# A change to a kernel

A Trainium2 kernel in Tile for eight cores. Each change is traced through the code before it is run; then its result is given, and at the end why.

## The inputs

From the reference program:

~~~python
D_MODEL = 1024
BATCH = 1
SEQ = 512
DEPTH = 2
CHUNK = 64
Q_BLOCK = 128
EPS = 1e-6
NEG = -1e30
H_A = 8
DA_NOPE = 64
DA_ROPE = 32
DA_V = 64
Q_LORA = 256
KV_LORA = 128
ROPE_THETA = 10000.0
H_B = 8
DH_B = 64
B_LEFT_CHUNKS = 8
REL_CLIP_B = 256
H_C = 4
DH_C = 64
H_D = 8
KV_D = 2
DH_D = 64
SWA_WINDOW = 128
D_LEFT_CHUNKS = SWA_WINDOW // CHUNK - 1
N_BUCKETS = 32
T5_MAX_DIST = 1024
N_BRANCH = 4
BRANCH_W = 512
N_EXPERTS = 64
TOP_K = 6
D_EXPERT = 256
D_SHARED = 256
ROUTED_SCALE = 2.5
MOE_BLOCK = 128
kernel_name = "hybrid_chunk_causal_mla_diff_swa_moe"
_drawn_inputs = setup_float32
def setup_float32(seed: int = 0) -> dict:
    key = jax.random.key(0)
    ks = jax.random.split(key, 32)
    L, D = DEPTH, D_MODEL
    f32 = jnp.float32
    def nrm(k, shape, scale):
        return jax.random.normal(k, shape, f32) * scale
    def gain(k, shape):
        return 1.0 + 0.02 * jax.random.normal(k, shape, f32)
    in_cols = sum(_in_sizes())
    return {
        "x": nrm(ks[0], (BATCH, SEQ, D), 1.0),
        "c": nrm(ks[1], (BATCH, D), 1.0),
        "ada_w": nrm(ks[2], (L, D, 6 * D), 0.5 * D ** -0.5),
        "ada_b": nrm(ks[3], (L, 6 * D), 0.02),
        "norm_mix_g": gain(ks[4], (L, D)),
        "norm_ffn_g": gain(ks[5], (L, D)),
        "w_in": nrm(ks[6], (L, D, in_cols), D ** -0.5),
        "q_norm_g": gain(ks[7], (L, Q_LORA)),
        "w_q_up": nrm(ks[8], (L, Q_LORA, H_A * (DA_NOPE + DA_ROPE)), Q_LORA ** -0.5),
        "kv_norm_g": gain(ks[9], (L, KV_LORA)),
        "w_kv_up": nrm(ks[10], (L, KV_LORA, H_A * (DA_NOPE + DA_V)), KV_LORA ** -0.5),
        "rel_bias_b": nrm(ks[11], (L, H_B, CHUNK + REL_CLIP_B), 0.2),
        "diff_lambda": nrm(ks[12], (L, 4, DH_C), 0.1),
        "diff_subln_g": gain(ks[13], (L, 2 * DH_C)),
        "sinks_d": nrm(ks[14], (L, H_D), 0.5),
        "t5_table": nrm(ks[15], (N_BUCKETS, H_C + H_D), 0.2),
        "w_branch": nrm(ks[16], (L, N_BRANCH, BRANCH_W, D), BRANCH_W ** -0.5),
        "w_out": nrm(ks[17], (L, D, D), D ** -0.5),
        "router_w": nrm(ks[18], (L, D, N_EXPERTS), D ** -0.5),
        "router_bias": nrm(ks[19], (L, N_EXPERTS), 0.01),
        "w_shared_gu": nrm(ks[20], (L, D, 2 * D_SHARED), D ** -0.5),
        "w_shared_down": nrm(ks[21], (L, D_SHARED, D), D_SHARED ** -0.5),
        "w_exp_gu": nrm(ks[22], (L, N_EXPERTS, D, 2 * D_EXPERT), D ** -0.5),
        "w_exp_down": nrm(ks[23], (L, N_EXPERTS, D_EXPERT, D), D_EXPERT ** -0.5),
        "final_norm_g": gain(ks[24], (D,)),
    }
def setup_float32(seed=0):
    import zlib
    import numpy as np
    out = dict(_drawn_inputs(seed))
    spreads = {}
    factors = {'q_norm_g': 7.285, 'kv_norm_g': 3.164, 'sinks_d': 8.0, 'final_norm_g': 2.87}
    for name, (base, spread) in spreads.items():
        noise = np.random.default_rng([zlib.crc32(name.encode()), seed]).standard_normal(out[name].shape)
        drawn = base * np.exp(spread * noise) if base else spread * noise
        out[name] = __import__('jax').numpy.asarray(drawn.astype(out[name].dtype))
    for name, factor in factors.items():
        out[name] = (out[name] * factor).astype(out[name].dtype)
    return out
def setup_inputs():
    return {k: jnp.asarray(v).astype(jnp.bfloat16) for k, v in setup_float32(0).items()}
~~~

## The kernel

This version passes the check below. Parts that the changes do not touch are left out, as marked.

~~~python
import math
import numpy as np
import ml_dtypes
import concourse.bass as bass
from concourse import mybir
BF = mybir.dt.bfloat16
HF = mybir.dt.float16
F32 = mybir.dt.float32
I32 = mybir.dt.int32
ACT = mybir.ActivationFunctionType
ALU = mybir.AluOpType
AX = mybir.AxisListType
GROUPS = [list(range(8))]
P = 128
KT = 8
# ... lines 16 to 76 left out
def kernel(tc, ins, outs):
# ... lines 78 to 80 left out
    pid = nc.partition_id()
# ... lines 82 to 85 left out
    with ExitStack() as es:
# ... lines 87 to 89 left out
        wp = es.enter_context(tc.sbuf_pool(name="wp", bufs=1))
        wexp = es.enter_context(tc.sbuf_pool(name="wexp", bufs=4))
        act = es.enter_context(tc.sbuf_pool(name="act", bufs=1))
        big = es.enter_context(tc.sbuf_pool(name="big", bufs=7))
        sm = es.enter_context(tc.sbuf_pool(name="sm", bufs=4))
# ... lines 95 to 98 left out
        def mm(p, l, r, start, stop, **k):
            nc.tensor.matmul(p, l, r, start=start, stop=stop, **k)
        def psa(name="mm"):
            return psA.tile([P, 512], F32, name=name, tag="mm")
        def pst(dtype=HF, name="tp"):
            return psT.tile([P, 1024 if dtype == HF else 512], dtype, name=name, tag="t")
        def big8(name, dtype=HF):
            return big.tile([P, 4096], dtype, name=name, tag="big8")
        def pso(name="o"):
            return psO.tile([P, 512], F32, name=name, tag="o")
        def ctile(key, shape, dtype, src=None, eng=None):
# ... lines 110 to 139 left out
        def load_ada(l):
            ts = []
            src = ins["ada_w"][l].rearrange("(k p) n -> p k n", p=P)
# ... lines 143 to 158 left out
        identh = ldc(nc.gpsimd, "identh", [P, P], HF)
# ... lines 160 to 174 left out
        def win_b(t, l):
            win_seg(t, l, 672, pair * 128 + 1952, 128)
            win_seg(t, l, 800, pair * 128 + 2464, 128)
            win_seg(t, l, 928, pid * 64 + 1440, 64)
            win_seg(t, l, 992, quad * 64 + 4128, 64)
            win_seg(t, l, 1056, pair * 128 + 2976, 128)
        def win_c(t, l):
            for n in (2, 3, 0, 1):
                win_seg(t, l, 1184 + 128 * n, pid * P + (4256 + 1024 * n), 128)
        def win_tile():
            return wp.tile([P, KT, 1696], BF, name="win", tag="win")
        win = win_tile()
        win_a(win, 0)
        onesh = cst.tile([P, P], HF, name="onesh")
        nc.vector.memset(onesh[:], 1.0)
        onesD = cst.tile([P, P], F32, name="onesD")
        nc.vector.memset(onesD[:], 1.0 / 1024)
        def rsqrt(dst, ms, p, n):
            it = sm.tile([P, 64], I32, name="rs_i", tag="rs_i", bufs=2)
            ta = sm.tile([P, 64], F32, name="rs_t", tag="rs_t", bufs=2)
            iv, tv = it[0:p, 0:n], ta[0:p, 0:n]
            nc.vector.tensor_scalar(iv, ms.bitcast(I32), 1, None, ALU.arith_shift_right)
            nc.vector.tensor_scalar(dst.bitcast(I32), iv, -1, 0x5F3759DF, ALU.mult, ALU.add)
            for _ in range(2):
                nc.vector.tensor_tensor(tv, dst, dst, ALU.mult)
                nc.vector.scalar_tensor_tensor(tv, tv, -0.5, ms, ALU.mult, ALU.mult)
                nc.vector.scalar_tensor_tensor(dst, tv, 1.5, dst, ALU.add, ALU.mult)
        xT = act.tile([P, KT, 64], F32, name="xT", tag="xT")
        pt = pst(BF, name="ptx")
        for k in range(KT):
            nc.tensor.transpose(pt[:, k * 64:k * 64 + 64], xtok[:, k * P:k * P + P], ident[0:64, 0:64])
        nc.vector.tensor_copy(xT[:].rearrange("p k t -> p (k t)"), pt[:])
        sh3 = [P, KT, 64]
        for i in range(2):
            pp = psa("f5")
            mm(pp[0:12, 0:384], t5t[:], onehot[:, 384 * i:384 * i + 384], True, True)
            nc.scalar.copy(fsb[:, 384 * i:384 * i + 384], pp[0:12, 0:384])
        F5 = dr.tile([12, 768], BF, name="F5")
        nc.sync.dma_start(out=F5[:], in_=fsb)
        fbs = []
        for l in range(2):
            nc.vector.tensor_copy(rows[l][:, 384:640], rows[l][:, 383:384].to_broadcast([1, 256]))
            fb = dr.tile([1, 640], BF, name=f"fb{l}")
            nc.sync.dma_start(out=fb[:], in_=rows[l])
            fbs.append(fb)
# ... lines 220 to 223 left out
        nc.scalar.activation(th[:], cf[:], ACT.Tanh, scale=0.5)
        nc.vector.scalar_tensor_tensor(th[:], th[:], 1.0, cf[:], ALU.add, ALU.mult)
        nc.vector.tensor_scalar(th[:], th[:], 0.5, None, ALU.mult)
        chl = cst.tile([P, KT, 2], BF, name="chl")
# ... lines 228 to 231 left out
        def do_ada(l, ada_t):
            pm = pso("pmod")
# ... lines 234 to 240 left out
        def ada_exchange(l, mod):
            allm = cst.tile([P, KT, 6], F32, name=f"allm{l}")
            with tc.collective(replica_groups=GROUPS, shared_outs=[allm[:]], sems=1) as cc:
                inc = cc.remote_dma_broadcast_einops(allm[:], mod[:], remote_sem=cc.sems[0], repeat="R p f -> S p R f")
                cc.wait_inc(cc.sems[0], inc, acquire=[allm[:]])
            part = allm[:].rearrange("p r s -> p (r s)").rearrange("p (j k) -> p j k", j=6)
            res = []
            for j, g in ((0, vget(gmix[l])), (3, vget(gffn[l]))):
                G = cst.tile([P, KT], F32, name=f"G{l}_{j}")
                nc.vector.scalar_tensor_tensor(G[:], part[:, j + 1, :], 1.0, g[:], ALU.add, ALU.mult)
                res.append((G, part[:, j, :]))
            g1h = cst.tile([P, KT], F32, name=f"g1h{l}")
            nc.vector.tensor_scalar(g1h[:], part[:, 2, :], 0.5, None, ALU.mult)
            return res, g1h, part[:, 5, :]
        mods = [None, None]
# ... lines 256 to 281 stand in the diff
                inc = cc.remote_dma_broadcast_einops(hall, ho[:, 0], remote_sem=cc.sems[0], repeat="R p k t -> S p k R t")
                cc.wait_inc(cc.sems[0], inc, acquire=[hall])
            nc.vector.tensor_tensor(ho[:, 1], hf[:], ho[:, 0], ALU.subtract)
            return hbuf.rearrange("p (k t) -> p k t", k=KT), ho
        def softmax(pS, W):
            negm = sm.tile([P, 1], F32, name="negm", tag="negm", bufs=8)
            nc.vector.tensor_reduce(negm[:], pS[:, 0:W], axis=AX.X, op=ALU.max, negate=True)
            pr = sm.tile([P, 512], HF, name="prob", tag="prob", bufs=3) if W <= 512 else None
            s = sm.tile([P, 1], F32, name="sum", tag="sum", bufs=8)
            nc.scalar.activation(pr[:, 0:min(W, 512)], pS[:, 0:W], ACT.Exp, bias=negm[:], accum_out=s[:])
            ri = sm.tile([P, 1], F32, name="ri", tag="ri", bufs=8)
            nc.vector.reciprocal(ri[:], s[:])
            return pr, ri
        def transposeP(pr, nb):
            pp = pst(name="ptp")
            for j in range(nb):
                nc.tensor.transpose(pp[:, j * P:j * P + P], pr[:, j * P:j * P + P], identh[:])
            PT = sm.tile([P, 512], HF, name="PT", tag="PT", bufs=3)
            nc.vector.tensor_copy(PT[:, 0:nb * P], pp[:, 0:nb * P])
            return PT
        def load_small1(l, W):
            wqu = wp.tile([P, 2, P], BF, name="wqu", tag="wqu")
            qs = ins["w_q_up"][l].rearrange("(k p) n -> p k n", p=P)
            if l:
                gate(wqu[0:1, 0, 0:1])
            nc.sync.dma_start(out=wqu[:, :, 0:96], in_=qs[:, :, bass.ds(pid * 96, 96)])
            nc.sync.dma_start(out=wqu[:, :, 96:112], in_=qs[:, :, bass.ds(pid * 96 + 80, 16)])
            nc.sync.dma_start(out=wqu[:, :, 112:128], in_=qs[:, :, bass.ds(pid * 96 + 64, 16)])
            wkvu = wp.tile([P, P], BF, name="wkvu", tag="wkvu")
            nc.sync.dma_start(out=wkvu[:], in_=ins["w_kv_up"][l][:, bass.ds(pid * P, P)])
            gqb = wp.tile([P, 3], BF, name="gqb", tag="gqb")
            nc.sync.dma_start(out=gqb[:, 0:2], in_=ins["q_norm_g"][l].rearrange("(k p) -> p k", p=P), allow_slow_non_contiguous=True)
            nc.sync.dma_start(out=gqb[:, 2:3], in_=ins["kv_norm_g"][l].rearrange("(k p) -> p k", p=P), allow_slow_non_contiguous=True)
            W.update(wqu=wqu, wkvu=wkvu, gqb=gqb)
        W0 = {}
        load_small1(0, W0)
        def toep(dst, src_row, start, n):
            base = src_row[:, bass.ds(start, n)] if not isinstance(start, int) else src_row[:, start:start + n]
            ap = bass.AP(tensor=base.tensor, offset=base.offset, ap=[[1, P], [1, n]], runtime_checks=base.runtime_checks)
            nc.sync.dma_start(out=dst, in_=ap)
        diag = ldc(nc.sync, "diag", [P, P], BF)
        maskd = ldc(nc.sync, "maskd", [P, 256], BF)
        nc.sync.dma_start(out=maskc, in_=C["maskc"][:][bass.ds(half, 1)].rearrange("a p n -> (a p) n"))
        toep(w2[:, 768:1024], F5[bass.ds(pid + 4, 1), :], 128, 256)
        toep(w2[:, 0:256], F5[bass.ds(pair, 1), :], half * 128, 256)
        toep(w2[:, 256:768], F5[bass.ds(pair, 1), :], (1 - half) * 128, 512)
        for l in range(2):
            toep(w2b[l], fbs[l][0:1, :], 0, 512)
        biasD = [cst.tile([P, 257], BF, name=f"biasD{l}") for l in range(2)]
        for l in range(2):
            nc.sync.dma_start(out=biasD[l][:, 256:257], in_=ins["sinks_d"][l:l + 1, bass.ds(pid, 1)].partition_broadcast(P).rearrange("p a b -> p (a b)"), allow_slow_non_contiguous=True)
            nc.sync.dma_start(out=lts[l], in_=ins["diff_lambda"][l:l + 1].rearrange("a s d -> a (s d)").partition_broadcast(P).rearrange("p a b -> p (a b)"), allow_slow_non_contiguous=True)
        sgl = [vload(nc.sync, ins["diff_subln_g"][l].rearrange("(p a) -> p a", a=1), 1, f"sg{l}") for l in range(2)]
        ropeq = ldc(nc.sync, "ropeq", [P, 512], F32)
        win_c(win, 0)
        def bias_setup():
            biasC = cst.tile([P, 768], BF, name="biasC")
# ... lines 339 to 343 left out
            for l in range(2):
                lam_init = 0.8 - 0.6 * math.exp(-0.3 * l)
                b = cst.tile([P, 512], BF, name=f"biasB{l}")
                nc.vector.tensor_copy(b[:], w2b[l][:, ::-1])
                nc.vector.tensor_tensor(b[:, 384:512], b[:, 384:512], diag[:], ALU.add)
                biasB.append(b)
# ... lines 350 to 353 left out
                nc.vector.tensor_reduce(ls[:], l2[:], axis=AX.X, op=ALU.add)
                nc.scalar.activation(ls[:], ls[:], ACT.Exp)
                lm = cst.tile([P, 1], F32, name=f"lm{l}")
                nc.vector.tensor_tensor(lm[:], ls[:, 1:2], ls[:, 0:1], ALU.subtract)
                nc.vector.tensor_scalar(lm[:], lm[:], -lam_init, None, ALU.add)
                lamt.append(lm)
                sg = vget(sgl[l])
                nc.vector.tensor_scalar(sg[:], sg[:], 1.0 - lam_init, None, ALU.mult)
                subg.append(sg)
            return biasB, biasC, lamt, subg
        def load_expert(l, e, tiles=None, hold=False):
            t, d = tiles or (wexp.tile([P, KT, 512], BF, name="wgu", tag="wgu", bufs=4), wexp.tile([P, 2, 1024], BF, name="wdn", tag="wdn", bufs=4))
            if hold:
                gate(t[0:1, 0, 0:1])
            src = ins["w_exp_gu"][l, e] if isinstance(e, int) else ins["w_exp_gu"][l][bass.ds(e, 1)].rearrange("a d n -> (a d) n")
            nc.sync.dma_start(out=t[:], in_=src.rearrange("(k p) n -> p k n", p=P))
            src = ins["w_exp_down"][l, e] if isinstance(e, int) else ins["w_exp_down"][l][bass.ds(e, 1)].rearrange("a d n -> (a d) n")
            nc.sync.dma_start(out=d[:], in_=src.rearrange("(k p) n -> p k n", p=P))
            return t, d
        def load_branch(l, W):
            wAB = wp.tile([P, 8, P], BF, name="wAB", tag="wAB")
            wD = wp.tile([P, 8, P], BF, name="wD", tag="wD")
            wC = wp.tile([P, 4, P], BF, name="wC", tag="wC")
            wb = ins["w_branch"][l]
            for dst, n in ((wD[0:64], 3), (wD[64:128], 3), (wAB[0:64], 0), (wAB[64:128], 1)):
                nc.sync.dma_start(out=dst, in_=wb[n].rearrange("(h p) d -> p h d", p=64)[:, :, bass.ds(pid * P, P)])
            nc.sync.dma_start(out=wC[:], in_=wb[2].rearrange("(h p) d -> p h d", p=P)[:, :, bass.ds(pid * P, P)])
            W.update(wAB=wAB, wD=wD, wC=wC)
        def load_moe(l, W):
            wr = wp.tile([P, 8, 64], BF, name="wr", tag="wr")
            nc.sync.dma_start(out=wr[:], in_=ins["router_w"][l].rearrange("(k p) n -> p k n", p=P))
            rbias = wp.tile([64, 64], BF, name="rbias", tag="rbias")
            nc.sync.dma_start(out=rbias[:], in_=ins["router_bias"][l:l + 1].partition_broadcast(64).rearrange("p a b -> p (a b)"))
            wsg = wp.tile([P, 8, 64], BF, name="wsg", tag="wsg")
# ... lines 388 to 395 stand in the diff
            gate(wo[0][0:1, 0, 0:1])
            for i in range(2):
                nc.sync.dma_start(out=wo[i][:], in_=ins["w_out"][l][512 * i:512 * i + 512, :].rearrange("(k p) n -> p k n", p=P))
            return wo
        for l in range(2):
            lam_init = 0.8 - 0.6 * math.exp(-0.3 * l)
            (G1, sh1), (G2, sh2) = mods[l][0]
            g1h, g2 = mods[l][1], mods[l][2]
            W = W0 if l == 0 else Wn
            h, ho = norm(G1, sh1)
            wqu, wkvu, gqb = W["wqu"], W["wkvu"], W["gqb"]
            pa = psa("pa")
            for i in range(2):
                for k in range(KT):
                    mm(pa[0:64, 0:416], ho[:, i, k, :], win[:, k, 0:416], i + k == 0, i == 1 and k == KT - 1)
            junk = act.tile([64, 256], F32, name="junk", tag="m0")
            ss2 = sm.tile([64, 2], F32, name="ss2", tag="ss2")
# ... lines 413 to 416 left out
            r2 = sm.tile([64, 2], F32, name="r2", tag="r2")
            rsqrt(r2[:], ss2[:], 64, 2)
            gq = wp.tile([P, 3], F32, name="gq", tag="gq")
            nc.vector.tensor_copy(gq[:], gqb[:])
            lo = act.tile([64, 512], F32, name="lo", tag="dx")
# ... lines 422 to 424 left out
            kr = sm.tile([64, 2, 32], F32, name="kr", tag="kr", bufs=2)
# ... lines 426 to 430 left out
            def proj(c0, name):
                pp = psa(name)
# ... lines 433 to 436 left out
            def job_bdq():
                pp = proj(416, "pBDq")
                T["BDq"] = act.tile([P, 512], HF, name="BDq", tag="BDq")
                nc.scalar.mul(T["BDq"][:], pp[:], 0.125)
                yield
            def job_bdk():
                pp = proj(544, "pBDk")
                T["BDk"] = act.tile([P, 512], HF, name="BDk", tag="BDk")
                nc.scalar.copy(T["BDk"][:], pp[:])
                yield
            def job_cq():
# ... lines 448 to 450 left out
                nc.scalar.mul(cqf[:], pp[:], 0.125)
                nc.vector.tensor_copy(Cq[:, 0:128], cqf[:, bass.ds(half * 128, 128)])
                nc.vector.tensor_copy(Cq[:, 128:256], cqf[:, bass.ds(384 - half * 128, 128)])
                T["Cq"] = Cq
                yield
            def job_ck():
                pp = proj(800, "pCk")
                T["Ck"] = act.tile([P, 512], HF, name="Ck", tag="Ck")
                nc.scalar.copy(T["Ck"][:], pp[:])
                yield
            def job_v():
                T["v"] = act.tile([P, 4, 256], HF, name="v", tag="v")
                for a in range(4):
                    pv = psa("pv")
                    for k in range(KT):
                        mm(pv[:, 0:256], h[:, k, a * P:a * P + P], win[:, k, 928:1184], k == 0, k == KT - 1)
                    nc.scalar.copy(T["v"][:, a, :], pv[:, 0:256])
                    yield
            def job_lora():
                ptl = psa("ptl")
# ... lines 471 to 491 left out
            def y_exchange(dst, src):
                with tc.collective(replica_groups=GROUPS, shared_outs=[dst], sems=1) as cc:
                    inc = cc.remote_dma_broadcast_einops(dst, src[:], remote_sem=cc.sems[0], repeat="R p f -> S p R f")
                    cc.wait_inc(cc.sems[0], inc, acquire=[dst])
            A = {}
            gt = []
            def job_aprep():
# ... lines 499 to 509 left out
                kA = act.tile([P, 2, 512], HF, name="kA", tag="kA")
# ... lines 511 to 528 left out
            def job_b(i):
                W = 128 * (i + 1)
# ... lines 531 to 536 left out
                PT = transposeP(pr, i + 1)
# ... lines 538 to 546 left out
            def job_d(i):
                pS = psa("sD")
                w0 = 0 if i else 128
                W = 257 - w0
# ... lines 551 to 557 left out
                PT = transposeP(pr, nb)
# ... lines 559 to 569 left out
            def job_c(sl):
                W = 256 if sl == 0 else 512
# ... lines 572 to 584 left out
                PT = transposeP(p0, nb)
# ... lines 586 to 599 left out
                nc.tensor.transpose(pT[:, 0:128], oc[:], identh[:])
                nc.scalar.activation(ys2[:, 256 + sl * P:384 + sl * P], pT[:, 0:128], ACT.Copy, scale=subg[l][:])
            def job_a(i):
                qA, kA, vA = A["q"], A["k"], A["v"]
                W = 128 * (i + 1)
                pS = psa("sA")
                for ii, (a0, b0) in enumerate(((0, 0), (0, 1), (1, 0))):
                    mm(pS[:, 0:W], qA[:, a0, i * P:i * P + P], kA[:, b0, 0:W], ii == 0, False)
                mm(pS[:, W - P:W], ident[:], diag[:], False, True)
                pr, ri = softmax(pS, W)
                nc.vector.tensor_scalar(pr[:, 0:W], pr[:, 0:W], ri[:], None, ALU.mult)
                yield
                PT = transposeP(pr, i + 1)
                yield
                if "poA" not in A:
                    A["poA"], A["nA"] = pso("oA"), 0
                A["nA"] += 1
                po = A["poA"]
                for j in range(i + 1):
                    mm(po[0:64, i * P:i * P + P], vA[:, j * 64:j * 64 + 64], PT[:, j * P:j * P + P], j == 0, j == i)
                if A["nA"] == 4:
                    nc.scalar.copy(ys1[0:64, :], po[0:64, :])
# ... lines 622 to 633 left out
            if l == 0:
                load_branch(0, W)
                ada[1] = load_ada(1)
                iota = ldc(nc.sync, "iota", [P, P], HF)
# ... lines 638 to 640 left out
                gfin = vecs(nc.sync, ins["final_norm_g"][:], "gfin")
            load_moe(l, W)
            wAB, wD, wC = W["wAB"], W["wD"], W["wC"]
            wr, rbias, wsg, wsd = W["wr"], W["rbias"], W["wsg"], W["wsd"]
            experts = []
            if l == 1:
                experts += [load_expert(l, 0), load_expert(l, 1)]
# ... lines 648 to 651 left out
            if l == 0:
                mod1 = do_ada(1, ada[1])
            gC, gD, gA, gB = gt
            pD1, pD2 = psa("brD1"), psa("brD2")
# ... lines 656 to 658 left out
            pC = pso("brC")
# ... lines 660 to 668 left out
            pA, pB = psa("brA"), psa("brB")
            for rr in range(8):
                mm(pA[:], wAB[0:64, rr, :], y1[0:64, rr, :], rr == 0, rr == 7)
                mm(pB[:], wAB[64:128, rr, :], y1[64:128, rr, :], rr == 0, rr == 7)
            nc.vector.scalar_tensor_tensor(m[0][:], gA[:], 1.0, pA[:], ALU.add, ALU.mult)
            nc.vector.tensor_tensor(m[0][:], m[0][:], m[2][:], ALU.add)
            nc.vector.scalar_tensor_tensor(m[1][:], gB[:], 1.0, pB[:], ALU.add, ALU.mult)
            mg = act.tile([P, 512], HF, name="mg", tag="BDq")
            nc.vector.tensor_tensor(mg[:], m[0][:], m[1][:], ALU.add)
            mo = act.tile([P, KT, 64], HF, name="mo", tag="BDk")
# ... lines 679 to 684 stand in the diff
                    mm(px[d // 4][:, (d % 4) * 64:(d % 4) * 64 + 64], wo[k // 4][:, k % 4, d * P:d * P + P], mo[:, k, :], k == 0, k == KT - 1)
            def x_add(p, g):
                for i in range(2):
                    xv = xT[:, 4 * i:4 * i + 4, :]
                    dx = act.tile([P, 4, 64], F32, name="dx", tag="dx")
                    nc.vector.tensor_tensor(dx[:], p[i][:, 0:256].rearrange("p (k t) -> p k t", t=64), g[:, 4 * i:4 * i + 4].unsqueeze(2).to_broadcast([P, 4, 64]), ALU.mult)
                    nc.vector.tensor_tensor(xv, xv, dx[:], ALU.add)
            x_add(px, g1h)
            if l == 0:
                experts.append(load_expert(l, 0, hold=True))
            h2, ho = norm(G2, sh2)
            pl = pso("plog")
            for i in range(2):
                for k in range(KT):
                    mm(pl[0:64, 0:64], ho[:, i, k, :], wr[:, k, :], i + k == 0, i == 1 and k == KT - 1)
            sc = act.tile([64, 64], F32, name="scores", tag="scores")
            nc.scalar.activation(sc[:], pl[0:64, 0:64], ACT.Tanh, scale=0.5)
# ... lines 702 to 704 left out
            t8 = sm.tile([64, 8], F32, name="t8", tag="t8")
            nc.vector.max(out=t8[:], in_=sel[:])
            gates = act.tile([64, 64], F32, name="gates", tag="gates")
            gs = sm.tile([64, 1], F32, name="gs", tag="gs")
# ... lines 709 to 713 left out
            with tc.collective(replica_groups=GROUPS, shared_outs=[gown[:]], sems=1) as cc:
                inc = cc.remote_dma_broadcast_einops(gown[:], gsend[:], remote_sem=cc.sems[0], rearrange="R p (S e) -> S p R e", sizes={"e": 8})
                cc.wait_inc(cc.sems[0], inc, acquire=[gown[:]])
            while len(experts) < 4:
                experts.append(load_expert(l, len(experts), hold=True))
            if l == 0:
                win = win_tile()
                Wn = {}
# ... lines 722 to 741 stand in the diff
            g128 = sm.tile([P, 32], F32, name="g128", tag="g128", bufs=1)
            nc.vector.tensor_copy(g128[:], pgt[:, 0:32])
            mask = sm.tile([P, 32], HF, name="mask", tag="mask", bufs=1)
            nc.vector.tensor_scalar(mask[:], g128[:], 0.0, None, ALU.is_gt)
            mbig = sm.tile([P, 32], F32, name="mbig", tag="mbig", bufs=1)
            nc.vector.tensor_scalar(mbig[:], mask[:], -8192.0, 8192.0, ALU.mult, ALU.add)
            pc = pso("pcum")
            mm(pc[:, 0:32], trih[:], mask[:], True, False, skip_group_check=True)
            for a in range(1, 4):
                mm(pc[:, 8 * a:32], onesh[:], mask[:, 0:32 - 8 * a], False, a == 3, skip_group_check=True)
            pcn = pso("pcnt")
            for a in range(4):
                mm(pcn[:, 0:8], onesh[:], mask[:, 8 * a:8 * a + 8], a == 0, a == 3)
            pos = sm.tile([P, 32], F32, name="pos", tag="pos", bufs=1)
            nc.vector.tensor_tensor(pos[:], pc[:, 0:32], mbig[:], ALU.add)
            cnt = sm.tile([1, 11], I32, name="cnt", tag="cnt", bufs=1)
            Am = big8("Am")[:].rearrange("p (a e s) -> p a e s", a=4, e=8)
            for e in range(8):
                for a in range(4):
                    nc.vector.tensor_scalar(Am[:, a, e, :], iota[:], pos[:, 8 * a + e:8 * a + e + 1], None, ALU.is_equal)
            cb = sm.tile([P, 8], F32, name="cb", tag="cb", bufs=1)
            nm = sm.tile([P, 4], F32, name="nm", tag="nm", bufs=1)
            eq = sm.tile([P, 3, 8], F32, name="eq", tag="eq", bufs=1)
            nc.vector.tensor_copy(cb[:], pcn[:, 0:8])
            nc.vector.tensor_reduce(nm[:, 0:1], cb[:], axis=AX.X, op=ALU.max)
            nc.vector.tensor_scalar(eq[:, 0], cb[:], nm[:, 0:1], None, ALU.is_equal)
# ... lines 768 to 774 stand in the diff
            nc.vector.tensor_copy(cnt[:, 8:10], nm[0:1, 0:2])
            nc.vector.tensor_copy(cnt[:, 10:11], nm[0:1, 3:4])
            pgo = sm.tile([P, 2, 4], F32, name="pgo", tag="pgo", bufs=1)
            pgm = sm.tile([P, 2, 4, 8], F32, name="pgm", tag="pgm", bufs=1)
            nc.vector.tensor_tensor(pgm[:, 0], pos[:].rearrange("p (a e) -> p a e", a=4), eq[:, 0:1].to_broadcast([P, 4, 8]), ALU.mult)
            nc.vector.tensor_tensor(pgm[:, 1], g128[:].rearrange("p (a e) -> p a e", a=4), eq[:, 0:1].to_broadcast([P, 4, 8]), ALU.mult)
            nc.vector.tensor_reduce(pgo[:], pgm[:], axis=AX.X, op=ALU.add)
            off = sm.tile([P, 1], F32, name="off", tag="off", bufs=1)
            nc.vector.tensor_scalar(off[:], nm[:, 0:1], 128.0, None, ALU.is_le)
            nc.vector.scalar_tensor_tensor(off[:], nm[:, 3:4], 0.5, off[:], ALU.is_gt, ALU.add)
            nc.vector.tensor_scalar(off[:], off[:], 8192.0, -128.0, ALU.mult, ALU.add)
            nc.vector.tensor_scalar(pgo[:, 0], pgo[:, 0], off[:], None, ALU.add)
            am9 = act.tile([P, 4, P], HF, name="am9", tag="m0")
            for a in range(4):
                nc.vector.tensor_scalar(am9[:, a, :], iota[:], pgo[:, 0, a:a + 1], None, ALU.is_equal)
            Xg = [None, None]
            for b in range(2):
                Xg[b] = big8(f"Xg{b}")[:].rearrange("p (k e s) -> p k e s", k=KT, e=4)
                for k in range(KT):
                    pp = psa("pgat")
                    for a in range(4):
                        mm(pp[:], htok[:, a, k * P:k * P + P], Am[:, a, 4 * b:4 * b + 4, :], a == 0, a == 3)
                    if b == 0 or k % 2 == 0:
# ... lines 798 to 807 stand in the diff
                    for k in range(4):
                        for a in range(4):
                            mm(pp[:, k * P:k * P + P], htok[:, a, (4 * k2 + k) * P:(4 * k2 + k) * P + P], am[:, a, :], a == 0, a == 3)
# ... lines 811 to 825 stand in the diff
                    for k in range(KT):
                        mm(pp[:, m4 * P:m4 * P + P], wgu[:, k, m4 * P:m4 * P + P], xs(k), k == 0, k == KT - 1)
                tt = sm.tile([P, 256], F32, name="tt", tag="tt", bufs=2)
                nc.scalar.activation(tt[:], pp[:, 0:256], ACT.Tanh, scale=0.5)
                nc.vector.scalar_tensor_tensor(tt[:], tt[:], 1.0, pp[:, 0:256], ALU.add, ALU.mult)
# ... lines 831 to 875 stand in the diff
                for e in range(8):
                    ne = nc.values_load(cnt[0:1, e:e + 1], min_val=0, max_val=512)
                    with tc.If(ne > 128):
                        wgu, wdn = load_expert(l, e, wx)
                        for rd in range(1, 4):
                            with tc.If(ne > 128 * rd):
                                pr_ = sm.tile([P, 32], F32, name="posr", tag="posr", bufs=1)
                                nc.vector.tensor_scalar(pr_[:], pos[:], -128.0 * rd, None, ALU.add)
                                am = sm.tile([P, 4, P], HF, name="amr", tag="prob", bufs=3)
                                for a in range(4):
                                    nc.vector.tensor_scalar(am[:, a, :], iota[:], pr_[:, 8 * a + e:8 * a + e + 1], None, ALU.is_equal)
                                xr = act.tile([P, KT, P], HF, name="xr", tag="hf")
                                gather1(am, xr)
                                agr = sm.tile([P, 512], HF, name="agr", tag="PT", bufs=3)
                                scatter_mat(agr[:], lambda a: (am[:, a, :], g128[:, 8 * a + e:8 * a + e + 1]))
                                ae = gateup(wgu, lambda k: xr[:, k, :])
                                yr_ = act.tile([P, 1024], HF, name="yrr", tag="sq")
                                down(wdn, ae, yr_[:])
                                for mt in range(8):
                                    py = psa("pyr")
# ... lines 896 to 908 stand in the diff
                with tc.collective(replica_groups=GROUPS, shared_outs=[yr[:, i]], sems=1) as cc:
                    inc = cc.remote_dma_broadcast_einops(yr[:, i], ysb[:, i].rearrange("p s k t -> p s (k t)"), remote_sem=cc.sems[0], rearrange="R p S f -> S p R f")
# ... lines 911 to 916 stand in the diff
        gf = vget(gfin)
        hf = norm_r(gf)
        fo = act.tile([64, 1024], BF, name="fo", tag="v")
        for i in range(2):
            pf = psa("pf")
            for k in range(4):
                nc.tensor.transpose(pf[0:64, k * P:k * P + P], hf[:, 4 * i + k, :], identf[:])
            (nc.scalar.copy if i else nc.vector.tensor_copy)(fo[:, 512 * i:512 * i + 512], pf[0:64, :])
        fall = wp.tile([64, 8, 1024], BF, name="fall", tag="win")
# ... lines 926 to 929 left out
~~~

## The check

Each version is built for the chip and then run in the instruction-level simulator with its race detector on. The run must end, and the outputs must be finite and agree with the reference within bounds. A version can fail by a data race, a semaphore race, a deadlock, NaN or inf, wrong values, a read of memory that it has not written, or a refusal by the build. The simulator fills memory that was never written with NaN and refuses most reads of bytes that still belong to an earlier tile. Tile gives a tile its slot at its first write; tiles of one tag take their slots in the order in which the code first writes them, while other ready work may be reordered; a deadlock over slots is found when the kernel is built.

## Change 1, to the kernel above

~~~diff
--- before.py
+++ after.py
@@ -256,26 +256,32 @@
         mods[0] = ada_exchange(0, do_ada(0, ada[0]))
         def gate(ap):
             nc.gpsimd.memset(ap, 0.0)
+        def warm(n):
+            pw = pso("warm")
+            for _ in range(n):
+                mm(pw[:], identh[:], onesh[:, 0:1].to_broadcast([P, 512]), True, True)
         def norm_r(G):
             sq = act.tile([P, KT, 64], F32, name="sq", tag="sq")
             nc.scalar.activation(sq[:], xT[:], ACT.Square)
             hf = act.tile([P, KT, 64], F32, name="hf", tag="hf")
             nc.vector.tensor_tensor(hf[:], xT[:], G[:].unsqueeze(2).to_broadcast(sh3), ALU.mult)
+            warm(6)
             s1 = sm.tile([P, 64], F32, name="s1", tag="s1", bufs=1)
             nc.vector.tensor_reduce(s1[:], sq[:].rearrange("p k t -> p t k"), axis=AX.X, op=ALU.add)
             pr = pso("pr")
             mm(pr[:, 0:64], onesD[:], s1[:], True, True)
             ms = sm.tile([P, 64], F32, name="ms", tag="ms", bufs=1)
             nc.vector.tensor_scalar(ms[:], pr[:, 0:64], EPS, None, ALU.add)
+            warm(14)
             r = sm.tile([P, 64], F32, name="r", tag="r", bufs=1)
             rsqrt(r[:], ms[:], P, 64)
             nc.vector.tensor_tensor(hf[:], hf[:], r[:].unsqueeze(1).to_broadcast(sh3), ALU.mult)
             return hf
         def norm(G, sh):
             hf = norm_r(G)
+            ho = act.tile([P, 2, KT, 64], HF, name="ho", tag="ho")
+            nc.vector.tensor_tensor(ho[:, 0], hf[:], sh.unsqueeze(2).to_broadcast(sh3), ALU.add)
             nc.vector.tensor_tensor(hf[:], hf[:], sh.unsqueeze(2).to_broadcast(sh3), ALU.add)
-            ho = act.tile([P, 2, KT, 64], HF, name="ho", tag="ho")
-            nc.scalar.copy(ho[:, 0], hf[:])
             hbuf = big8("hall")[:]
             hall = hbuf.rearrange("p (k r t) -> p k r t", r=8, k=KT)
             with tc.collective(replica_groups=GROUPS, shared_outs=[hall], sems=1) as cc:
@@ -388,8 +394,8 @@
             sg_src = ins["w_shared_gu"][l].rearrange("(k p) n -> p k n", p=P)
             nc.sync.dma_start(out=wsg[:, :, 0:32], in_=sg_src[:, :, bass.ds(pid * 32, 32)])
             nc.sync.dma_start(out=wsg[:, :, 32:64], in_=sg_src[:, :, bass.ds(pid * 32 + 256, 32)])
-            wsd = wp.tile([32, 1024], BF, name="wsd", tag="wsd")
-            nc.sync.dma_start(out=wsd[:], in_=ins["w_shared_down"][l][bass.ds(pid * 32, 32), :])
+            wsd = wp.tile([P, 1024], BF, name="wsd", tag="wsd")
+            nc.sync.dma_start(out=wsd[96:128, :], in_=ins["w_shared_down"][l][bass.ds(pid * 32, 32), :])
             W.update(wr=wr, rbias=rbias, wsg=wsg, wsd=wsd)
         def load_wo(l):
             wo = [wexp.tile([P, 4, 1024], BF, name="wo", tag="wgu", bufs=4) for _ in range(2)]
@@ -679,6 +685,7 @@
             with tc.collective(replica_groups=GROUPS, shared_outs=[mo[:]], sems=1) as cc:
                 inc = cc.remote_dma_broadcast_einops(mo[:], mg[:], remote_sem=cc.sems[0], rearrange="R p (S f) -> S p R f", sizes={"f": 64})
                 cc.wait_inc(cc.sems[0], inc, acquire=[mo[:]])
+            warm(10)
             px = [psa("pxo"), psa("pxo")]
             for d in range(KT):
                 for k in range(KT):
@@ -722,20 +729,12 @@
                 win_a(win, 1)
                 win_b(win, 1)
                 win_c(win, 1)
-                mods[1] = ada_exchange(1, mod1)
             htok = big8("htok")[:].rearrange("p (a d) -> p a d", a=4)
             for a in range(4):
                 pt = pst(name="pth")
                 for k in range(KT):
                     nc.tensor.transpose(pt[:, k * P:k * P + P], h2[:, k, a * P:a * P + P], identh[:])
                 nc.scalar.copy(htok[:, a, :], pt[:])
-            psg = psa("psg")
-            for k in range(KT):
-                mm(psg[0:64, :], wsg[:, k, :], h2[:, k, :], k == 0, k == KT - 1)
-            st_ = act.tile([32, 512], F32, name="st_", tag="sq")
-            su = act.tile([32, 512], F32, name="su", tag="dx")
-            nc.scalar.activation(st_[:], psg[0:32, :], ACT.Tanh, scale=0.5)
-            nc.scalar.mul(su[:], psg[32:64, :], 0.5)
             pgt = pso("pgt")
             mm(pgt[:, 0:32], identw[:, 64:192], gown[:, 0::2, :], True, False)
             mm(pgt[:, 0:32], identw[:, 0:128], gown[:, 1::2, :], False, True)
@@ -768,7 +767,7 @@
             nc.vector.tensor_tensor(eq[:, 1], eq[:, 0], iota[:, 0:8], ALU.mult)
             nc.vector.tensor_scalar(eq[:, 2], cb[:], 128.0, None, ALU.is_gt)
             nc.vector.tensor_reduce(nm[:, 1:3], eq[:, 1:3], axis=AX.X, op=ALU.add)
-            nc.vector.tensor_scalar(nm[:, 3:4], nm[:, 0:1], 256.0, None, ALU.is_gt)
+            nc.vector.tensor_scalar(nm[:, 3:4], nm[:, 0:1], 224.0, None, ALU.is_gt)
             nc.vector.scalar_tensor_tensor(nm[:, 3:4], nm[:, 2:3], 1.5, nm[:, 3:4], ALU.is_gt, ALU.add)
             nc.vector.tensor_scalar(nm[:, 1:2], nm[:, 1:2], 7.0, None, ALU.min)
             nc.vector.tensor_copy(cnt[:, 0:8], cb[0:1, :])
@@ -798,10 +797,19 @@
                         nc.scalar.copy(Xg[b][:, k, :, :], pp[:].rearrange("p (e s) -> p e s", e=4))
                     else:
                         nc.vector.tensor_copy(Xg[b][:, k, :, :], pp[:].rearrange("p (e s) -> p e s", e=4))
-                if b == 0:
-                    nc.vector.scalar_tensor_tensor(st_[:], st_[:], 1.0, psg[0:32, :], ALU.add, ALU.mult)
-                    aS = act.tile([32, 512], HF, name="aS", tag="gate3")
-                    nc.vector.tensor_tensor(aS[:], st_[:], su[:], ALU.mult)
+            y9 = W["wsd"]
+            ag9 = act.tile([P, 512], HF, name="ag9", tag="m3")
+            psg = psa("psg")
+            for k in range(KT):
+                mm(psg[0:64, :], wsg[:, k, :], h2[:, k, :], k == 0, k == KT - 1)
+            st_ = act.tile([P, 512], F32, name="st_", tag="sq")
+            su = act.tile([P, 512], F32, name="su", tag="dx")
+            nc.scalar.activation(st_[96:128, :], psg[0:32, :], ACT.Tanh, scale=0.5)
+            nc.scalar.copy(su[96:128, :], psg[0:32, :])
+            nc.vector.scalar_tensor_tensor(st_[96:128, :], st_[96:128, :], 1.0, su[96:128, :], ALU.add, ALU.mult)
+            su2 = act.tile([P, 512], F32, name="su2", tag="hf")
+            nc.scalar.mul(su2[96:128, :], psg[32:64, :], 0.5)
+            nc.vector.tensor_tensor(ag9[96:128, :], st_[96:128, :], su2[96:128, :], ALU.mult)
             def gather1(am, xr):
                 for k2 in range(2):
                     pp = psa("pgr")
@@ -811,15 +819,17 @@
                     (nc.scalar.copy if k2 else nc.vector.tensor_copy)(xr[:, 4 * k2:4 * k2 + 4, :], pp[:].rearrange("p (k s) -> p k s", k=4))
             x9 = act.tile([P, KT, P], HF, name="x9", tag="qA")
             gather1(am9, x9)
+            ysb = big8("ysb")[:].rearrange("p (i s k t) -> p i s k t", i=2, s=8, k=4)
+            nc.gpsimd.memset(ysb, 0.0)
             AgT = big8("AgT")[:].rearrange("p (e t) -> p e t", e=8)
-            def scatter_mat(dst, src):
+            def scatter_mat(dst, src, n=P):
                 pt = pst(name="ptA")
                 for a in range(4):
                     ap, gc = src(a)
                     ag = sm.tile([P, P], HF, name="ag", tag="ag", bufs=4)
                     nc.vector.tensor_scalar(ag[:], ap, gc, None, ALU.mult)
                     nc.tensor.transpose(pt[:, a * P:a * P + P], ag[:], identh[:])
-                nc.vector.tensor_copy(dst, pt[:, 0:512])
+                nc.vector.tensor_copy(dst[0:n], pt[0:n, 0:512])
             def gateup(wgu, xs):
                 pp = psa("pgu")
                 for m4 in range(4):
@@ -831,45 +841,14 @@
                 ae = sm.tile([P, 256], HF, name="ae", tag="ae", bufs=2)
                 nc.vector.tensor_tensor(ae[:], tt[:], pp[:, 256:512], ALU.mult)
                 return ae
-            def down(wdn, ae, dst):
+            def down(wdn, ae, dst, n=P):
                 for hf2 in range(2):
                     py = pso("pdn")
                     for k in range(2):
                         mm(py[:], ae[:, k * P:k * P + P], wdn[:, k, hf2 * 512:hf2 * 512 + 512], k == 0, k == 1)
-                    (nc.scalar.copy if hf2 else nc.vector.tensor_copy)(dst[:, hf2 * 512:hf2 * 512 + 512], py[:])
-            Y = [None, None]
-            y9 = act.tile([P, 1024], HF, name="y9", tag="kA")
-            ag9 = act.tile([P, 512], HF, name="ag9", tag="m3")
-            ysb = None
-            prev = None
-            for e in range(10):
-                if e < 8:
-                    wgu, wdn = experts[e]
-                    ae = gateup(wgu, lambda k, e=e: Xg[e // 4][:, k, e % 4, :])
-                    if e < 4:
-                        experts.append(load_expert(l, e + 4))
-                    if e == 4:
-                        eidx = nc.sync.value_load(cnt[0:1, 9:10], min_val=0, max_val=7)
-                        experts.append(load_expert(l, eidx))
-                        if l == 0:
-                            load_small1(1, Wn)
-                            load_branch(1, Wn)
-                    scatter_mat(AgT[:, e, :], lambda a, e=e: (Am[:, a, e, :], g128[:, 8 * a + e:8 * a + e + 1]))
-                elif e == 8:
-                    wgu, wdn = experts[e]
-                    ae = gateup(wgu, lambda k: x9[:, k, :])
-                    scatter_mat(ag9[:], lambda a: (am9[:, a, :], pgo[:, 1, a:a + 1]))
-                if prev is not None:
-                    pe, pw, pae = prev
-                    if pe == 8:
-                        down(pw, pae, y9[:])
-                    else:
-                        if pe % 4 == 0:
-                            Y[pe // 4] = big8(f"Y{pe // 4}")[:].rearrange("p (e d) -> p e d", e=4)
-                        down(pw, pae, Y[pe // 4][:, pe % 4, :])
-                prev = (e, wdn, ae) if e < 9 else None
-            ysb = big8("ysb")[:].rearrange("p (i s k t) -> p i s k t", i=2, s=8, k=4)
-            nc.gpsimd.memset(ysb, 0.0)
+                    (nc.scalar.copy if hf2 else nc.vector.tensor_copy)(dst[0:n, hf2 * 512:hf2 * 512 + 512], py[0:n])
+            if l == 0:
+                mods[1] = ada_exchange(1, mod1)
             many = nc.values_load(cnt[0:1, 10:11], min_val=0, max_val=2)
             with tc.If(many > 0):
                 wx = (wexp.tile([P, KT, 512], BF, name="wgu", tag="wgu", bufs=4), wexp.tile([P, 2, 1024], BF, name="wdn", tag="wdn", bufs=4))
@@ -896,13 +875,40 @@
                                     mm(py[:], yr_[:, mt * P:mt * P + P], agr[:], True, True)
                                     yv = ysb[:, mt // 4, :, mt % 4, :]
                                     nc.vector.tensor_tensor(yv, yv, py[:].rearrange("p (s t) -> p s t", s=8), ALU.add)
+            Y = [None, None]
+            prev = None
+            for e in range(10):
+                if e < 8:
+                    wgu, wdn = experts[e]
+                    ae = gateup(wgu, lambda k, e=e: Xg[e // 4][:, k, e % 4, :])
+                    if e < 4:
+                        experts.append(load_expert(l, e + 4))
+                    if e == 4:
+                        eidx = nc.sync.value_load(cnt[0:1, 9:10], min_val=0, max_val=7)
+                        experts.append(load_expert(l, eidx))
+                        if l == 0:
+                            load_small1(1, Wn)
+                            load_branch(1, Wn)
+                    scatter_mat(AgT[:, e, :], lambda a, e=e: (Am[:, a, e, :], g128[:, 8 * a + e:8 * a + e + 1]))
+                elif e == 8:
+                    wgu, wdn = experts[e]
+                    ae = gateup(wgu, lambda k: x9[:, k, :])
+                    scatter_mat(ag9, lambda a: (am9[:, a, :], pgo[:, 1, a:a + 1]), 96)
+                if prev is not None:
+                    pe, pw, pae = prev
+                    if pe == 8:
+                        down(pw, pae, y9, 96)
+                    else:
+                        if pe % 4 == 0:
+                            Y[pe // 4] = big8(f"Y{pe // 4}")[:].rearrange("p (e d) -> p e d", e=4)
+                        down(pw, pae, Y[pe // 4][:, pe % 4, :])
+                prev = (e, wdn, ae) if e < 9 else None
             yr = big8("yr")[:].rearrange("p (i r f) -> p i r f", i=2, r=8)
             for i in range(2):
                 for mt in range(4 * i, 4 * i + 4):
                     py = psa("py")
-                    mm(py[:], wsd[:, mt * P:mt * P + P], aS[:], True, False)
                     for e in range(8):
-                        mm(py[:], Y[e // 4][:, e % 4, mt * P:mt * P + P], AgT[:, e, :], False, False)
+                        mm(py[:], Y[e // 4][:, e % 4, mt * P:mt * P + P], AgT[:, e, :], e == 0, False)
                     mm(py[:], y9[:, mt * P:mt * P + P], ag9[:], False, True)
                     yv = ysb[:, i, :, mt % 4, :]
                     nc.vector.tensor_tensor(yv, yv, py[:].rearrange("p (s t) -> p s t", s=8), ALU.add)
@@ -911,6 +917,8 @@
                     cc.wait_inc(cc.sems[0], inc, acquire=[yr[:, i]])
             pz = [psa("pz"), psa("pz")]
             for i in range(2):
+                if i:
+                    warm(8)
                 for k in range(KT):
                     mm(pz[i][:, 0:256], identh[:], yr[:, i, k, :], k == 0, k == KT - 1)
             x_add(pz, g2)
~~~

### Trace

**Step 1. The hunks in order.**
- 256: adds `warm(n)`, a `pso` tile (tag "o") written by n matmuls of `identh` by a broadcast column of `onesh`. It is called twice in `norm_r`. `ho[:, 0]` moves to a VectorE add ahead of the in-place add on `hf`.
- 388: `wsd` grows to [P, 1024], with the weights loaded into partitions 96 to 127.
- 679: `warm(10)` before `px`.
- 722: `ada_exchange(1, mod1)` and the `psg` block leave this place.
- 768: the threshold goes from 256 to 224.
- 798: the shared-expert block comes back after the gathers, on partitions 96 to 127 of `st_` ("sq"), `su` ("dx"), `su2` ("hf") and `ag9` ("m3"). `y9` is now `W["wsd"]`.
- 811: `ysb` (big8) and its memset move up; `scatter_mat` gets n.
- 831: `down` gets n, the expert loop leaves, and `ada_exchange` lands before `many`. The `tc.If(many > 0)` block now follows directly.
- 896: the expert loop reappears after the If block. The separate `wsd` by `aS` matmul goes, and start becomes `e == 0`.
- 911: `warm(8)` between the two `pz` halves.

**Step 2. warm.** Is any operand unwritten? `identh` is loaded by `ldc` at line 159 and `onesh` is memset at `nc.vector.memset(onesh[:], 1.0)`, both before the first `norm_r`. The output is [P, 512] F32, which is 2048 bytes, one bank. Each call has a fresh tile, each matmul starts its own group, and nothing reads the result. The moving operand keeps the partition step in dim 0 and repeats one element along the free dim. In `norm_r` the first warm tile, `pr` and the second warm tile come in that order on tag "o", and `pr` is read by the `ms` add. None of them waits on a later one.

**Step 3. ho.** `nc.vector.tensor_tensor(ho[:, 0], hf[:], sh...)` reads `hf` before the in-place add rewrites it, and writes the same sum rounded to HF. `ho[:, 1]` then subtracts `ho[:, 0]` from the updated `hf`. The values match the earlier form.

**Step 4. The packed shared expert.** Do 96 rows suffice for the tenth slot group? `am9` holds positions 128 and up of the largest expert, shifted by -128. With `nm[:, 0] <= 224`, slots run 0 to 95. Above 224, `nm[:, 3]` is positive, and `off` adds 8192, so no `iota` matches. Rows 0 to 95 of `y9` come from `down(pw, pae, y9, 96)` and those of `ag9` from `scatter_mat(ag9, ..., 96)`. Rows 96 to 127 come from the weight DMA and from the final `ag9[96:128, :]` multiply. All 128 rows are written before `mm(py[:], y9[...], ag9[:], False, True)`.

The operands on the engines: the STT has `st_[96:128]` and `su[96:128]`, both SBUF in one quadrant. The last multiply has `st_` and `su2`, again both at 96. The two ScalarE reads from `psg[0:32]` and `psg[32:64]` are PSUM inputs with 32 partitions. The product (tanh + 1) times gate times half of up is the earlier formula. BF `wsd` against HF was also the pairing of the removed matmul, so the dtypes do not newly mix. This part holds.

**Step 5. big8, seven slots.** The first writes per layer are hall, lall, y2all, y1all, hall(2), htok, Am, Xg0, Xg1, ysb, AgT, Y0, Y1, yr. AgT is the eleventh; the first hall, lall, y2all and y1all were last read ahead of hall(2), so their slots are free. Y0 is the twelfth; hall(2) is last read by `psg`, now before the loop. Y1 is the thirteenth, at pe = 4; Xg0 is done after the e = 3 gateup, and htok after the If block. This chain has no cycle by itself.

**Step 6. wgu and wdn, four slots each, at the If block.** How many are held there? In layer 0, `load_wo` takes two slots of tag "wgu", which `px` reads and releases. `while len(experts) < 4` then completes experts 0, 1, 2 and 3, all DMA-written into `wgu`/`wdn`. That is 4 of `bufs=4` on both tags.

Their readers are `gateup(wgu, ...)` and `down(pw, pae, ...)` in `for e in range(10)`, e = 0 to 3 (down of expert 0 at e = 1). Before the change that loop preceded the If block, so every earlier weight could be consumed before `wx` was filled. Now the loop follows it.

Inside the block: `wx = (wexp.tile(..., tag="wgu", bufs=4), wexp.tile(..., tag="wdn", bufs=4))`, and `wgu, wdn = load_expert(l, e, wx)` does `nc.sync.dma_start(out=t[:], ...)`, the first write of the fifth wgu tile. It needs a slot that only the release of expert 0 can give, and that release depends on the gateup of expert 0.

**Step 7. Can gateup of expert 0 go ahead of the If block?** It reads `Xg[0]` and `experts[0]`, both ready, so data alone would permit it. But it begins with `pp = psa("pgu")`, tag "mm". The block contains `gather1` (`pgr`), `gateup` (`pgu`) and `py = psa("pyr")`, the same tag, written earlier in the code. Tiles of one tag are first written in code order, so the loop's `pgu` cannot get its bank before the block's "mm" tiles have theirs. The block is one scheduling unit, so those come only when the whole block goes.

The same holds for `tt` and `ae`, which `gateup` writes on shared tags on both sides. `scatter_mat` in the block likewise precedes the loop's on `pst` and `ag`.

So: the block waits for a wgu slot, the slot waits for gateup of expert 0, and that gateup waits for the block. The wdn tag closes a second cycle, since `down` for expert 0 needs the `ae` of that gateup. Whether `many` is 0 at run time does not matter; slots are assigned while building.

**Step 8. Layer 1 and other places.** Layer 1 has `load_expert(l, 0)` and `load_expert(l, 1)` early, then the `while` fills to four, so the same cycle arises there. `ada_exchange(1, mod1)` moved later is still before `mods[1]` is read at the top of layer 1. `py` with start at `e == 0` opens the group and `y9` closes it. `wsd` is overwritten by `down` only in rows 0 to 95, which nothing else reads. The memset of `ysb` precedes the block that adds to it.

**Step 9. Weighing.** Numbers, operands and partitions of the packed expert hold up. The one fault is the order of the overflow block and the expert loop: a fifth tile on two four-slot tags whose four holders are read only later, with the "mm" order barring the readers from going first. It does not depend on a schedule or on data, so the forecast is a deadlock over slots, found when the kernel is built.

Verdict before the run: it deadlocks (chance of passing: 6 in 100).

### Result

The version deadlocked.

~~~text
concourse.bass_interp.DeadlockException: Deadlock detected!
Tile wgu_1658 (needed by I-1657, BassTileConditionalBlock from kernel.py::853) is waiting for a slot of tag 'wgu' (without tag= or offset=, a tile's tag is its name) of pool 'wexp' (bufs=4); all of that tag's slots are held by wgu_1225, wgu_1318, wgu_1323, wgu_1328.
If the tiles on a line above must be live at the same time, raise bufs= for their tag or give some of them another tag.
Core 0, ins I-4941, InstMatmult from kernel.py::100 deadlocked waiting for instruction I-2478, InstMatmult from kernel.py::100 to start in instruction I-4941
Core 0, ins I-4941, InstMatmult from kernel.py::100 deadlocked waiting for instruction I-2626, InstMatmult from kernel.py::100 to start in instruction I-4941
Core 0, ins I-4941, InstMatmult from kernel.py::100 deadlocked waiting for instruction I-1657, BassTileConditionalBlock from kernel.py::853 to start in instruction I-4941
Core 0, ins I-4941, InstMatmult from kernel.py::100 deadlocked waiting for instruction I-2757, InstMatmult from /op
~~~

## Trying a fix

Step 6 found it, with step 7: the fifth tile `wgu_1658`, needed by the conditional block I-1657, finds `wgu_1225`, `wgu_1318`, `wgu_1323` and `wgu_1328` on all four slots. Prefetching only three experts leaves `wx` a slot and keeps the block early; expert 3 follows it.

~~~diff
--- before.py
+++ after.py
@@ -722,5 +722,5 @@
                 inc = cc.remote_dma_broadcast_einops(gown[:], gsend[:], remote_sem=cc.sems[0], rearrange="R p (S e) -> S p R e", sizes={"e": 8})
                 cc.wait_inc(cc.sems[0], inc, acquire=[gown[:]])
-            while len(experts) < 4:
+            while len(experts) < 3:
                 experts.append(load_expert(l, len(experts), hold=True))
             if l == 0:
@@ -876,4 +876,5 @@
                                     yv = ysb[:, mt // 4, :, mt % 4, :]
                                     nc.vector.tensor_tensor(yv, yv, py[:].rearrange("p (s t) -> p s t", s=8), ALU.add)
+            experts.append(load_expert(l, 3, hold=True))
             Y = [None, None]
             prev = None
~~~

At the block each tag holds three experts in both layers, so `wx` takes the fourth slot and releases it at the block's end, where expert 3 gets it. The list again has four entries when the loop starts, so its indices stand. The big8 count of step 5 is unchanged. What remains is a second fault that the deadlock hid, such as in the packed `wsd` tile, its rounding to BF, or the warm matmuls. Chance of passing: 77 in 100.

The patched version passed the check.

The run bears out that `wx` finds a slot with three experts held ahead of the block; the patched version was not run on a chip. The patch cures the fault for the check and keeps the block before the loop. It gives up the load of expert 3 ahead of the block. Moving the block behind the loop again is another place to mend. The single run tested no hunk of the change alone.

## Why change 1 failed

The rule comes from the message: a tile whose tag has every slot held waits for a release. A conditional block goes as one unit, so where every slot of a tag is held by tiles from ahead of the block, a slot for a tile first written inside it must come from readers that can run before it.

Before the change the expert loop stood ahead of the block. The weights were consumed there, and tiles of tag "mm" were first written in that same order, so `wx` found released slots.

On a chip. The build stops while the instructions are being ordered, so no program exists and nothing reaches a chip.

The trace in hindsight. Steps 6 and 7 decided it: four holders, a fifth tile, and readers barred by the order of tag "mm".

Two counts are false. Step 4, "the tenth slot group": `am9` goes with `e == 8`, the ninth; the trip e = 9 only drains `prev`. Step 4, "The two ScalarE reads from `psg[0:32]` and `psg[32:64]`": there are three, Tanh and copy on `psg[0:32]`, mul on `psg[32:64]`. Step 6 is also too narrow in "only the release of expert 0 can give": the release of any of the four holders would give a slot, but the `gateup` of each stands behind the block. Its range "e = 0 to 3" is one trip short for the readers: the `down` of expert 3 is on the trip e = 4.

Step 5 rested on left-out lines for the last read of the first hall. The `wdn` cycle of step 7 and the layer 1 cycle of step 8 are not shown in the printed message. The message shows a matmul waiting for the block to start, but it does not name tag "mm": that part of the cycle is read from the code. The packed shared expert ran in the patched version, whose outputs agreed with the reference within bounds.

To carry over. When a loop that consumes preloaded weights is moved behind a conditional block, count the slots of each tag the block first writes against the tiles still held, and ask whether anything, such as another tag shared with the block, puts their readers after it.
